# A change to a kernel

A Trainium2 kernel in Tile for eight cores. Each change is traced through the code before it is run; then its result is given, and at the end why.

## The inputs

From the reference program:

~~~python
D_MODEL = 1024
BATCH = 1
SEQ = 1024
DEPTH = 1
GRID_W = 64
CTX_LEN = 256
N_MIXERS = 2
A_HEADS = 4
A_DK = 128
A_DV = 256
N_DIR = 2
CHUNK = 64
D_FF = 2816
EPS = 1e-6
A_PROJ = 2 * A_HEADS * A_DK + A_HEADS * A_DV + D_MODEL + 2 * N_DIR * A_HEADS
N_A = sum(1 for i in range(DEPTH) if i % N_MIXERS == 0)
N_B = DEPTH - N_A
kernel_name = "hybrid_mlstm_shortconv_convglu_prefix_dit"
_drawn_inputs = setup_float32
def setup_float32(seed: int = 0) -> dict:
    key = jax.random.key(0)
    ks = jax.random.split(key, 24)
    nrm = lambda k, s, sc: jax.random.normal(k, s, jnp.float32) * sc
    D = D_MODEL
    b_i = nrm(ks[10], (N_A, N_DIR, A_HEADS), 0.1)
    b_f = jnp.linspace(3.0, 6.0, A_HEADS, dtype=jnp.float32) + nrm(ks[11], (N_A, N_DIR, A_HEADS), 0.1)
    a_b_gate = jnp.stack([b_i, b_f], axis=1).reshape(N_A, 2 * N_DIR * A_HEADS)
    return {
        "x": nrm(ks[0], (BATCH, SEQ, D), 1.0),
        "c": nrm(ks[1], (BATCH, D), 1.0),
        "ctx": nrm(ks[2], (BATCH, CTX_LEN, D), 1.0),
        "c_ctx": nrm(ks[3], (D,), 1.0),
        "w_mod": nrm(ks[4], (DEPTH, D, 6 * D), 0.5 * D ** -0.5),
        "b_mod": nrm(ks[5], (DEPTH, 6 * D), 0.02),
        "g_mix": 1.0 + nrm(ks[6], (DEPTH, D), 0.05),
        "g_ffn": 1.0 + nrm(ks[7], (DEPTH, D), 0.05),
        "a_w_in": nrm(ks[8], (N_A, D, A_PROJ), D ** -0.5),
        "a_b_gate": a_b_gate,
        "a_head_gain": 1.0 + nrm(ks[9], (N_A, A_HEADS * A_DV), 0.05),
        "a_w_out": nrm(ks[12], (N_A, A_HEADS * A_DV, D), (A_HEADS * A_DV) ** -0.5),
        "b_w_in": nrm(ks[13], (N_B, D, 3 * D), D ** -0.5),
        "b_w_conv": nrm(ks[14], (N_B, 3, D), 3 ** -0.5),
        "b_w_out": nrm(ks[15], (N_B, D, D), D ** -0.5),
        "f_w_up": nrm(ks[16], (DEPTH, D, 2 * D_FF), D ** -0.5),
        "f_w_conv": nrm(ks[17], (DEPTH, 3, D_FF), 3 ** -0.5),
        "f_b_conv": nrm(ks[18], (DEPTH, D_FF), 0.02),
        "f_w_down": nrm(ks[19], (DEPTH, D_FF, D), D_FF ** -0.5),
        "g_final": 1.0 + nrm(ks[20], (D,), 0.05),
    }
def setup_float32(seed=0):
    import zlib
    import numpy as np
    out = dict(_drawn_inputs(seed))
    spreads = {}
    factors = {'g_ffn': 3.643, 'a_head_gain': 6.609, 'f_b_conv': 8.0}
    for name, (base, spread) in spreads.items():
        noise = np.random.default_rng([zlib.crc32(name.encode()), seed]).standard_normal(out[name].shape)
        drawn = base * np.exp(spread * noise) if base else spread * noise
        out[name] = __import__('jax').numpy.asarray(drawn.astype(out[name].dtype))
    for name, factor in factors.items():
        out[name] = (out[name] * factor).astype(out[name].dtype)
    return out
def setup_inputs():
    return {k: jnp.asarray(v).astype(jnp.bfloat16) for k, v in setup_float32(0).items()}
~~~

## The kernel

This version passes the check below. Parts that the changes do not touch are left out, as marked.

~~~python
import numpy as np
import concourse.bass as bass
from concourse import mybir
from concourse.replica_groups import get_cc_xor_peer_info
BF = mybir.dt.bfloat16
F32 = mybir.dt.float32
ALU = mybir.AluOpType
ACT = mybir.ActivationFunctionType
AX = mybir.AxisListType
P = 128
D = 1024
KD = 8
DFF = 2816
NF = 22
EPS = 1e-6
GROUPS = [list(range(8))]
BIG = 1.0e30
def input_shard_spec():
    return {}
def kernel(tc, ins, outs):
    nc = tc.nc
    out = outs[0]
    pid = nc.partition_id()
# ... lines 24 to 30 left out
    w_out = ins["a_w_out"][0]
# ... lines 32 to 52 left out
    with ExitStack() as es:
# ... lines 54 to 57 left out
        es1 = ExitStack()
# ... lines 59 to 61 left out
        def psb(shape, dt=F32):
            return pp.tile(shape, dt, name="ps", tag="ps")
        def pss(shape, dt=F32):
            return pg.tile(shape, dt, name="pss", tag="pss")
        ET = mybir.EngineType
        order_a = tc.manual_schedule(engines={ET.PE, ET.DVE, ET.Activation, ET.SP})
        order_a.__enter__()
        crow = e1.tile([16, P], BF, name="crow")
# ... lines 70 to 72 left out
        wm1 = e1.tile([P, KD, 256], BF, name="wm1")
        nc.sync.dma_start(out=wm1[:], in_=w_mod[:, bass.ds(pid * 256, 256)].rearrange("(k p) c -> p k c", p=P))
        identb = cp.tile([P, P], BF, name="identb")
        nc.scalar.dma_start(out=identb[:], in_=eye_d[:])
        xl = e1.tile([P, 4, D], BF, name="xl")
        for c in range(4):
            nc.sync.dma_start(out=xl[:, c, :], in_=x[bass.ds(half * 512 + c * P, P), :])
        xc = e1.tile([P, 2, D], BF, name="xc")
        onesf = cp.tile([P, P], F32, name="onesf")
        nc.vector.memset(onesf[:], 1.0)
        nones = cp.tile([4, P], F32, name="nones")
        nc.vector.memset(nones[:], -1.0)
        onesb = cp.tile([P, P], BF, name="onesb")
        nc.vector.memset(onesb[:], 1.0)
        zf = cp.tile([P, 8], F32, name="zf")
        nc.vector.memset(zf[:], 0.0)
        lf = ep.tile([P, 2, 8], F32, name="lf")
        nc.vector.memset(lf[:], 0.0)
        off = ep.tile([P, 2, 8], F32, name="off")
        nc.vector.memset(off[:], 0.0)
        epst = cp.tile([P, 2], F32, name="epst")
        nc.vector.memset(epst[:, 0:1], D * EPS)
        nc.vector.memset(epst[:, 1:2], EPS)
        negbig = cp.tile([2, 512], F32, name="negbig")
        nc.vector.memset(negbig[:], -BIG)
        vrow2 = ep.tile([56, P], BF, name="vrow2")
        nc.scalar.dma_start(out=vrow2[0:48, :], in_=b_mod[0].rearrange("(j p) -> j p", p=P))
        nc.scalar.dma_start(out=vrow2[48:56, :], in_=ins["g_mix"][0].rearrange("(f p) -> f p", p=P))
        ctab = cp.tile([P, 4], F32, name="ctab")
        nc.gpsimd.dma_start(out=ctab[:], in_=tab_d[bass.ds(pid, 1), :].broadcast_to([P, 4]))
        bgt = ep.tile([P, 16], BF, name="bgt")
        nc.gpsimd.dma_start(out=bgt[:], in_=ins["a_b_gate"][0:1, :].broadcast_to([P, 16]))
        selt = cp.tile([2, 2, P], F32, name="selt")
        nc.gpsimd.dma_start(out=selt[:].rearrange("p a b -> p (a b)"), in_=sel_d[:])
        identf_t = cp.tile([P, P], F32, name="identf_t")
        nc.vector.tensor_copy(out=identf_t[:], in_=identb[:])
        identf = identf_t[:]
        def warm(t, n, w=512):
            for _ in range(n):
                nc.tensor.matmul(t[:, 0:w], lhsT=identb[:], rhs=wm1[:, 0:2, :].rearrange("p a b -> p (a b)")[:, 0:w], start=True, stop=True)
        cth = e1.tile([16, P], F32, name="cth")
# ... lines 114 to 116 left out
        csl = e1.tile([16, P], BF, name="csl")
# ... lines 118 to 120 left out
        scT = ep.tile([P, 2, KD], BF, name="scT")
# ... lines 122 to 126 left out
        m1c = e1.tile([P, 2, 2], F32, name="m1c")
# ... lines 128 to 130 left out
        m1 = e1.tile([4, P], F32, name="m1")
        nc.vector.tensor_copy(out=m1[:], in_=psr[:])
        m1all = e1.tile([4, 8, P], F32, name="m1all")
        with tc.collective(replica_groups=GROUPS, shared_outs=[m1all[:]], sems=1, stream="m1") as cc:
            (recv,) = cc.sems
            inc = cc.remote_dma_broadcast_einops(m1all[:], m1[:], remote_sem=recv, repeat="R p f -> S p R f")
            cc.wait_inc(recv, inc, acquire=[m1all[:]])
        wg = ep.tile([P, KD, 16], BF, name="wg")
        nc.vector.tensor_copy(out=xc[0:1, 0, 0:1], in_=m1[0:1, 0:1])
# ... lines 140 to 142 left out
        wkv = ep.tile([P, KD, 384], BF, name="wkv")
        nc.sync.dma_start(out=wkv[:, :, 0:128], in_=w_in[:, bass.ds(head * 128 + 512, 128)].rearrange("(k p) c -> p k c", p=P))
        nc.sync.dma_start(out=wkv[:, :, 128:384], in_=w_in[:, bass.ds(head * 256 + 1024, 256)].rearrange("(k p) c -> p k c", p=P))
        cstf = cp.tile([P, 4, P], F32, name="cstf")
        nc.sync.dma_start(out=cstf[:].rearrange("p a b -> p (a b)"), in_=cst_d[:])
        wq = ep.tile([P, KD, 128], BF, name="wq")
        nc.sync.dma_start(out=wq[:], in_=w_in[:, bass.ds(head * 128, 128)].rearrange("(k p) c -> p k c", p=P))
        wm2 = ep.tile([P, KD, 512], BF, name="wm2")
        nc.sync.dma_start(out=wm2[:], in_=w_mod[:, bass.ds(pid * 512 + 2048, 512)].rearrange("(k p) c -> p k c", p=P))
        wo = ep.tile([P, KD, 256], BF, name="wo")
        nc.sync.dma_start(out=wo[:], in_=w_in[:, bass.ds(head * 256 + 2048, 256)].rearrange("(k p) c -> p k c", p=P))
        gainB = ep.tile([P, 256], BF, name="gainB")
        nc.sync.dma_start(out=gainB[:], in_=ins["a_head_gain"][0:1, bass.ds(head * 256, 256)].broadcast_to([P, 256]))
        wout = wp.tile([P, KD, D], BF, name="wout")
        nc.sync.dma_start(out=wout[:, 0:4, :], in_=w_out[0:512, :].rearrange("(k p) c -> p k c", p=P))
        vrow = ep.tile([104, P], BF, name="vrow")
# ... lines 159 to 162 left out
        xo = ep.tile([P, D], BF, name="xo")
# ... lines 164 to 166 left out
        GRP = [(0, 4), (4, 8), (8, 12), (12, 16), (16, 20), (20, 22)]
        wup, wupg, wupv = [], [], []
        for gi, (a, b) in enumerate(GRP):
            wu = wp.tile([P, 2 * KD, (b - a) * P], BF, name=f"wu{gi}")
            wup.append(wu)
            wupg.append(wu[:, 0:KD, :])
            wupv.append(wu[:, KD:2 * KD, :])
        def load_up(gi):
            a, b = GRP[gi]
            nc.sync.dma_start(out=wupg[gi], in_=w_up[:, a * P:b * P].rearrange("(k p) c -> p k c", p=P))
            nc.sync.dma_start(out=wupv[gi], in_=w_up[:, DFF + a * P:DFF + b * P].rearrange("(k p) c -> p k c", p=P))
        ss = e1.tile([P, 6], F32, name="ss")
        junk = e1.tile([P, D], BF, name="junk")
        junk2 = e1.tile([P, D], BF, name="junk2")
        junk3 = e1.tile([P, D], BF, name="junk3")
        rs = e1.tile([P, 6], F32, name="rs")
        xn = e1.tile([P, 6, D], BF, name="xn")
        src = [xl[:, 0, :], xl[:, 1, :], xl[:, 2, :], xl[:, 3, :], xc[:, 0, :], xc[:, 1, :]]
        def sq_act(i):
            nc.scalar.activation(junk[:], src[i], ACT.Square, accum_out=ss[:, i:i + 1])
        def sq_dve(i):
            nc.vector.scalar_tensor_tensor(junk2[:], src[i], 1.0, src[i], ALU.mult, ALU.mult, accum_out=ss[:, i:i + 1])
        def rstd(a, b):
            nc.scalar.activation(rs[:, a:b], ss[:, a:b], ACT.Ln, bias=epst[:, 0:1])
            nc.scalar.activation(rs[:, a:b], rs[:, a:b], ACT.Exp, scale=-0.5)
        def norm(i):
            nc.vector.tensor_scalar(xn[:, i, :], src[i], rs[:, i:i + 1], 32.0, ALU.mult, ALU.mult)
        hxT = ep.tile([P, KD, 768], BF, name="hxT")
        psv2 = pss([P, 56], BF)
        nc.tensor.transpose(psv2[:], vrow2[:], identb[0:56, 0:56])
        vec2 = cp.tile([P, 56], F32, name="vec2")
        nc.vector.tensor_copy(out=vec2[:], in_=psv2[:])
        jk = pss([P, 512])
        warm(jk, 4)
        pts = [psb([P, 2, 512], BF) for _ in range(4)]
        ptc = [psb([P, 4, 256], BF) for _ in range(2)]
        def tr(c):
            for k in range(KD):
                if c < 4:
                    nc.tensor.transpose(pts[k // 2][:, k % 2, c * P:(c + 1) * P], xn[:, c, k * P:(k + 1) * P], identb[:])
                else:
                    nc.tensor.transpose(ptc[k // 4][:, k % 4, (c - 4) * P:(c - 3) * P], xn[:, c, k * P:(k + 1) * P], identb[:])
        sq_act(0)
        rstd(0, 1)
        sq_dve(1)
        norm(0)
        tr(0)
        warm(jk, 1)
        sq_act(2)
        rstd(1, 3)
        sq_dve(3)
        norm(1)
        norm(2)
        tr(1)
        warm(jk, 1)
        tr(2)
        sq_act(4)
        rstd(3, 5)
        norm(3)
        norm(4)
        tr(3)
        sq_act(5)
        rstd(5, 6)
        ps = pss([P, 8, 2, 2])
        for r in range(8):
            nc.tensor.transpose(ps[:, r, :, :].rearrange("p i j -> p (i j)"), m1all[:, r, :], identf[0:4, 0:4])
        mod1 = cp.tile([P, 16, 2], F32, name="mod1")
        nc.vector.tensor_tensor(mod1[:].rearrange("p (r j) i -> p r j i", j=2), ps[:].rearrange("p r i j -> p r j i"), vec2[:, 0:16].rearrange("p (r j) -> p r j", j=2).unsqueeze(3).to_broadcast([P, 8, 2, 2]), ALU.add)
        A1 = cp.tile([P, 2, KD], F32, name="A1")
        for i in range(2):
            nc.vector.scalar_tensor_tensor(A1[:, i, :], mod1[:, 8:16, i], 1.0, vec2[:, 48:56], ALU.add, ALU.mult)
        bgh = ep.tile([P, 4], BF, name="bgh")
        nc.vector.tensor_copy(out=bgh[:], in_=bgt[:].rearrange("p (j h) -> p j h", h=4)[:, :, bass.ds(head, 1)].rearrange("p j h -> p (j h)"))
        norm(5)
        jk3 = pss([P, 512])
        tr(4)
        tr(5)
        warm(jk3, 3)
        def ev_act(o, i, k, v):
            nc.scalar.activation(o, i, ACT.Identity, bias=mod1[:, k, v:v + 1], scale=A1[:, v, k:k + 1])
        def ev_dve(o, i, k, v):
            nc.vector.tensor_scalar(o, i, A1[:, v, k:k + 1], mod1[:, k, v:v + 1], ALU.mult, ALU.add)
        for k in range(KD):
            (ev_act if k // 2 in (0, 2) else ev_dve)(hxT[:, k, 0:512], pts[k // 2][:, k % 2, :], k, 0)
        for k in range(KD):
            (ev_act if k < 4 else ev_dve)(hxT[:, k, 512:768], ptc[k // 4][:, k % 4, :], k, 1)
        es2.close()
        e2 = es1.enter_context(tc.sbuf_pool(name="e2", bufs=1, reuse_waits="tile"))
        e3 = es1.enter_context(tc.sbuf_pool(name="e3", bufs=2, reuse_waits="tile"))
        Ks = ep.tile([P, 6, P], BF, name="Ks")
        Vs = ep.tile([P, 6, 257], BF, name="Vs")
        nc.gpsimd.memset(Vs[:, :, 256:257], 1.0)
        maskm = e2.tile([P, 2, P], BF, name="maskm")
        nc.gpsimd.tensor_copy(out=maskm[:], in_=cstf[:, 2:4, :])
        pks = {}
        def kv(i, ks=range(KD)):
            if i not in pks:
                pks[i] = psb([P, 384])
            for k in ks:
                nc.tensor.matmul(pks[i][:], lhsT=hxT[:, k, i * P:(i + 1) * P], rhs=wkv[:, k, :], start=(k == 0), stop=(k == KD - 1))
        def kv_out(i):
            nc.scalar.activation(Ks[:, i, :], pks[i][:, 0:128], ACT.Copy, scale=128.0 ** -0.5)
            nc.scalar.activation(Vs[:, i, 0:256], pks[i][:, 128:384], ACT.Copy)
        pgt = pss([P, 6, 16])
        def gates(tiles, ks):
            for q, k in enumerate(ks):
                for i in tiles:
                    nc.tensor.matmul(pgt[:, i, :], lhsT=hxT[:, k, i * P:(i + 1) * P], rhs=wg[:, k, :], start=(i == 0 and q == 0), stop=(q == KD - 1), skip_group_check=True)
        gates(range(4), (0, 2, 1, 3, 6, 4, 7, 5))
        kv(0)
        gates(range(4, 6), (4, 0, 5, 1, 6, 2, 7, 3))
        kv(1)
        gt = ep.tile([P, 6, 4], F32, name="gt")
        nc.vector.tensor_tensor(gt[:].unsqueeze(3), pgt[:].rearrange("p i (j h) -> p i j h", h=4)[:, :, :, bass.ds(head, 1)], bgh[:].unsqueeze(1).unsqueeze(3).to_broadcast([P, 6, 4, 1]), ALU.add)
        af = ep.tile([P, 6, 2], F32, name="af")
        nc.vector.scalar_tensor_tensor(af[:], gt[:, :, 2:4], -1.0, gt[:, :, 2:4], ALU.mult, ALU.max)
# ... lines 283 to 298 left out
        av = ep.tile([P, 2, 6], F32, name="av")
# ... lines 300 to 302 left out
        am = ep.tile([P, 4], F32, name="am")
        nc.vector.tensor_reduce(am[:, 0:2], av[:, :, 0:4], AX.X, ALU.max)
        nc.vector.tensor_reduce(am[:, 2:4], av[:, :, 4:6], AX.X, ALU.max)
        on_f, on_b = ctab[:, 0:1], ctab[:, 1:2]
        tmpc = ep.tile([P, 4], F32, name="tmpc")
        asel = ep.tile([P, 4], F32, name="asel")
        RG = ep.tile([P, 2, 2], F32, name="RG")
        nc.vector.tensor_copy(out=RG[:, 0, 1:2], in_=pb[:, 0, 4:5])
        nc.vector.tensor_copy(out=RG[:, 1, 1:2], in_=pb[:, 1, 0:1])
        gctx = ep.tile([P, 2], F32, name="gctx")
        nc.vector.tensor_copy(out=gctx[:], in_=pb[:, :, 7])
        nc.vector.tensor_scalar(tmpc[:], av[:, 0, 0:4], on_b, None, ALU.mult)
        nc.vector.scalar_tensor_tensor(asel[:], av[:, 1, 0:4], on_f, tmpc[:], ALU.mult, ALU.add)
        kv_out(1)
        pam = pss([4, P])
        nc.tensor.transpose(pam[:], am[:], identf)
        par = psb([2, 512])
        for c in range(4):
            nc.tensor.transpose(par[:, c * P:(c + 1) * P], av[:, :, c], identf)
        mx = ep.tile([4, 1], F32, name="mx")
        nc.vector.tensor_reduce(mx[:], pam[:], AX.X, ALU.max)
        dg = ep.tile([4, 4], F32, name="dg")
        nc.vector.tensor_scalar(dg[:], identf[0:4, 0:4], mx[:], None, ALU.mult)
        arow = e2.tile([2, 512], F32, name="arow")
        nc.vector.tensor_copy(out=arow[:], in_=par[:])
        pmx = pss([P, 4])
        nc.tensor.matmul(pmx[:], lhsT=nones[:], rhs=dg[:], start=True, stop=True)
        kv(2, range(4, 8))
        kv(3)
        kv_out(2)
        nc.vector.tensor_copy(out=RG[:, :, 0], in_=pmx[:, 0:2])
        sumr = ep.tile([P, 2], F32, name="sumr")
        tm2 = ep.tile([P, 2], F32, name="tm2")
        nc.vector.tensor_scalar(tm2[:], RG[:, 0, :], on_b, None, ALU.mult)
        nc.vector.scalar_tensor_tensor(sumr[:], RG[:, 1, :], on_f, tm2[:], ALU.mult, ALU.add)
        nR4 = ep.tile([P, 2], F32, name="nR4")
        nc.vector.tensor_scalar(nR4[:], pmx[:, 2:4], 0.0, None, ALU.min)
        sall = ep.tile([1, 8, 2], F32, name="sall")
        with tc.collective(replica_groups=GROUPS, shared_outs=[sall[:]], sems=1, stream="sc") as cc:
            (recv,) = cc.sems
            inc = cc.remote_dma_broadcast_einops(sall[:], sumr[0:1, :], remote_sem=recv, repeat="R p f -> S p R f")
            cc.wait_inc(recv, inc, acquire=[sall[:]])
        wst = ep.tile([P, 4], F32, name="wst")
        nc.scalar.activation(wst[:], asel[:], ACT.Exp, bias=sumr[:, 0:1])
        kv_out(3)
        wcx = ep.tile([P, 2, 2], F32, name="wcx")
        for d in range(2):
            nc.scalar.activation(wcx[:, d, :], av[:, d, 4:6], ACT.Exp, bias=nR4[:, d:d + 1])
        pq = psb([P, 512])
        for k in range(KD):
            nc.tensor.matmul(pq[:], lhsT=wq[:, k, :], rhs=hxT[:, k, 0:512], start=(k == 0), stop=(k == KD - 1))
        Kw = e2.tile([P, 4, P], BF, name="Kw")
        MX = e2.tile([2, 2, 512], F32, name="MX")
        for c in range(4):
            nc.vector.tensor_scalar(Kw[:, c, :], Ks[:, c, :], wst[:, c:c + 1], None, ALU.mult)
        nc.vector.tensor_tensor_scan(MX[:, 1, ::-1], arow[:, ::-1], negbig[:], -BIG, ALU.max, ALU.max)
        pkt = psb([P, 512], BF)
        for c in range(4):
            nc.tensor.transpose(pkt[:, c * P:(c + 1) * P], Ks[:, c, :], identb[:])
        pst = psb([P, 257])
        for c in range(4):
            nc.tensor.matmul(pst[:], lhsT=Kw[:, c, :], rhs=Vs[:, c, :], start=(c == 0), stop=(c == 3))
        QT = e2.tile([P, 512], BF, name="QT")
        nc.scalar.activation(QT[:], pq[:], ACT.Copy)
        Cown = e2.tile([P, 260], BF, name="Cown")
        nc.gpsimd.memset(Cown[:, 257:260], 0.0)
        nc.scalar.activation(Cown[:, 0:257], pst[:], ACT.Copy)
        Cpar = e2.tile([P, 257], BF, name="Cpar")
        with tc.collective(replica_groups=GROUPS, shared_outs=[Cpar[:]], sems=1, stream="st") as cc:
            (recv,) = cc.sems
            for arm in tc.SwitchCoreId([mybir.EngineType.Pool], n=128):
                peer = get_cc_xor_peer_info(arm.logical, 1, node_id_4=arm.node_id_4)
                cc.remote_dma(Cpar[:], Cown[:, 0:257], remote_sem=recv, pid=peer.peer_pid, routing_id=peer.peer_routing_id, dma_engine_mask=peer.peer_dma_mask)
                cc.wait_inc(recv, peer.peer_dma_mask.bit_count(), acquire=[Cpar[:]])
        nc.scalar.activation(wout[0:1, 4:5, 0:1], Cown[0:1, 0:1].unsqueeze(1), ACT.Copy)
        nc.sync.dma_start(out=wout[:, 4:8, :], in_=w_out[512:1024, :].rearrange("(k p) c -> p k c", p=P))
        load_up(0)
        load_up(1)
        Et = e2.tile([P, 2, 2560], BF, name="Et")
        def W(d, c):
            return Et[:, d, c * 512:(c + 1) * 512]
        Ein = e2.tile([P, 2, 512], BF, name="Ein")
        Qin = e2.tile([P, 2, 512], BF, name="Qin")
        pMs = {}
        def decay(d):
            for c in range(4):
                lo, hi = (c * P, 512) if d == 0 else (0, (c + 1) * P)
                nc.scalar.activation(W(d, c)[:, lo:hi], pMs[d][:, lo:hi], ACT.Exp, bias=av[:, d, c:c + 1])
        def mask(d):
            dv = Et[:, d, :].rearrange("p (c t) -> p c t", t=640)[:, :, 0:P]
            nc.vector.tensor_tensor(dv, dv, maskm[:, d, :].unsqueeze(1).to_broadcast([P, 4, P]), ALU.min)
        def bmax(d):
            pMs[d] = pss([P, 512])
            nc.tensor.matmul(pMs[d][:], lhsT=selt[:, d, :], rhs=MX[:, d, :], start=True, stop=True)
        KT = e2.tile([P, 512], BF, name="KT")
        nc.scalar.activation(KT[:], pkt[:], ACT.Copy)
        bmax(1)
        kv(4)
        nc.vector.tensor_tensor_scan(MX[:, 0, :], arow[:], negbig[:], -BIG, ALU.max, ALU.max)
        decay(1)
        partner = head * 2 + 1 - half
        sp_ = ep.tile([1, 2], F32, name="sp_")
        bcum = ep.tile([P, 2, 4], F32, name="bcum")
        nc.vector.tensor_tensor(bcum[:].rearrange("p d i -> p i d"), gt[:, 0:4, 0:2], av[:, :, 0:4].rearrange("p d i -> p i d"), ALU.subtract)
        Rce = ep.tile([P, 2], F32, name="Rce")
        nc.vector.tensor_sub(Rce[:], gctx[:], nR4[:])
        nc.vector.tensor_copy(out=sp_[:], in_=sall[:, bass.ds(partner, 1), :].rearrange("p a b -> p (a b)"))
        bmax(0)
        kv(5, range(4))
        psp = psb([P, 2])
        nc.tensor.matmul(psp[:, 0:1], lhsT=nones[0:1, :], rhs=sp_[:, 0:1], start=True, stop=True)
        nc.tensor.matmul(psp[:, 1:2], lhsT=onesf[0:1, :], rhs=sp_[:, 1:2], start=True, stop=True)
        kv(5, range(4, 8))
        po0 = psb([P, 2, 256])
        pSs = [psb([P, 512]) for _ in range(4)]
        po1 = psb([P, 2, 256])
        pos = [po0, po1]
        for c in range(4):
            nc.tensor.matmul(pSs[c][:], lhsT=KT[:, c * P:(c + 1) * P], rhs=QT[:], start=True, stop=True)
        def oproj(q):
            for c in range(2):
                for k in range(KD):
                    nc.tensor.matmul(pos[q][:, c, :], lhsT=hxT[:, k, (q * 2 + c) * P:(q * 2 + c + 1) * P], rhs=wo[:, k, :], start=(k == 0), stop=(k == KD - 1))
        oproj(0)
        oproj(1)
        sg = e2.tile([P, 4, 256], F32, name="sg")
        def sig(q):
            s_ = sg[:, 2 * q:2 * q + 2, :]
            nc.scalar.activation(s_, pos[q][:], ACT.Exp, scale=-1.0)
            nc.scalar.activation(s_, s_, ACT.Ln, bias=1.0)
            nc.scalar.activation(s_, s_, ACT.Exp, scale=-1.0)
            nc.gpsimd.tensor_tensor(s_, s_, gainB[:].unsqueeze(1).to_broadcast([P, 2, 256]), ALU.mult)
        def score(d, c):
            lo, hi = (c * P, 512) if d == 0 else (0, (c + 1) * P)
            nc.vector.scalar_tensor_tensor(W(d, c)[:, lo:hi], W(d, c)[:, lo:hi], es_[:, d, c:c + 1], pSs[c][:, lo:hi], ALU.min, ALU.mult)
        RP = ep.tile([P, 2], F32, name="RP")
        gP = ep.tile([P, 2], F32, name="gP")
        nc.vector.scalar_tensor_tensor(RP[:], ctab[:, 0:2], psp[:, 0:1], ctab[:, 2:4], ALU.mult, ALU.add)
        nc.vector.tensor_scalar(gP[:], ctab[:, 0:2], psp[:, 1:2], None, ALU.mult)
        Rm = ep.tile([P, 2], F32, name="Rm")
        nc.vector.tensor_max(Rm[:], Rce[:], RP[:])
        nR = ep.tile([P, 2], F32, name="nR")
        nc.vector.scalar_tensor_tensor(nR[:], Rm[:], -1.0, gP[:], ALU.mult, ALU.subtract)
        es_ = ep.tile([P, 2, 4], F32, name="es_")
        for d in (1, 0):
            nc.scalar.activation(es_[:, d, :], av[:, d, 0:4], ACT.Exp, bias=nR[:, d:d + 1])
        Rin = ep.tile([P, 2], F32, name="Rin")
        nc.vector.tensor_add(Rin[:], Rm[:], gP[:])
        cw = ep.tile([P, 2, 2], F32, name="cw")
        nc.vector.tensor_sub(cw[:, 0, :], Rce[:], Rm[:])
        nc.vector.tensor_sub(cw[:, 1, :], RP[:], Rm[:])
        kv_out(4)
        decay(0)
        kv_out(5)
        for d in range(2):
            nc.scalar.activation(Ein[:, d, :], pMs[d][:], ACT.Exp, bias=Rin[:, d:d + 1])
        nc.scalar.activation(cw[:], cw[:], ACT.Exp)
        sig(0)
        mask(1)
        score(1, 0)
        Kcw = e2.tile([P, 2, 2, P], BF, name="Kcw")
        def kcw(c2):
            for d in range(2):
                nc.vector.tensor_scalar(Kcw[:, d, c2, :], Ks[:, 4 + c2, :], wcx[:, d, c2:c2 + 1], None, ALU.mult)
        score(1, 1)
        score(1, 2)
        score(1, 3)
        kcw(0)
        mask(0)
        score(0, 0)
        kcw(1)
        for d in range(2):
            nc.vector.tensor_scalar(Ein[:, d, :], Ein[:, d, :], 1.0, None, ALU.min)
            nc.gpsimd.tensor_tensor(Qin[:, d, :], Ein[:, d, :], QT[:], ALU.mult)
        score(0, 1)
        Cctx = e2.tile([P, 2, 257], F32, name="Cctx")
        pcx = [psb([P, 257]) for _ in range(2)]
        for d in range(2):
            for c in range(2):
                nc.tensor.matmul(pcx[d][:], lhsT=Kcw[:, d, c, :], rhs=Vs[:, 4 + c, :], start=(c == 0), stop=(c == 1))
            nc.scalar.activation(Cctx[:, d, :], pcx[d][:], ACT.Copy, scale=cw[:, 0, d:d + 1])
        sig(1)
        psm2 = pss([P, 4])
        for j in range(4):
            for k in range(KD):
                nc.tensor.matmul(psm2[:, j:j + 1], lhsT=wm2[:, k, j * P:(j + 1) * P], rhs=scT[:, 0, k:k + 1], start=(k == 0), stop=(k == KD - 1))
        m2c = ep.tile([P, 4], F32, name="m2c")
        nc.vector.tensor_copy(out=m2c[:], in_=psm2[:])
        psr2 = pss([4, P])
        nc.tensor.transpose(psr2[:], m2c[:], identf)
        m2 = ep.tile([4, P], F32, name="m2")
        nc.vector.tensor_copy(out=m2[:], in_=psr2[:])
        m2all = ep.tile([4, 8, P], F32, name="m2all")
        with tc.collective(replica_groups=GROUPS, shared_outs=[m2all[:]], sems=1, stream="m2") as cc:
            (recv,) = cc.sems
            inc = cc.remote_dma_broadcast_einops(m2all[:], m2[:], remote_sem=recv, repeat="R p f -> S p R f")
            cc.wait_inc(recv, inc, acquire=[m2all[:]])
        Cin = e2.tile([P, 2, 257], BF, name="Cin")
        for d in range(2):
            nc.vector.scalar_tensor_tensor(Cin[:, d, :], Cpar[:], cw[:, 1, d:d + 1], Cctx[:, d, :], ALU.mult, ALU.add)
        pfl = pss([P, 2, 4, 2])
        for d in range(2):
            for c in range(4):
                nc.tensor.transpose(pfl[:, d, c, :], MX[:, d, c * P:(c + 1) * P], identf[0:2, 0:2])
        flo = ep.tile([P, 2, 4], F32, name="flo")
# ... lines 508 to 511 left out
        den = ep.tile([P, 4, 2], F32, name="den")
        hs = ep.tile([P, 4], F32, name="hs")
        yp = e2.tile([P, 4, 256], BF, name="yp")
        yall = e2.tile([64, 8, 256], BF, name="yall")
        pns, pds, hhs, hts = {}, {}, {}, {}
        def pv(j):
            pds[j] = pss([P, 2])
            pns[j] = psb([P, 2, 256])
            for d in range(2):
                ws = [(W(d, c)[:, j * P:(j + 1) * P], Vs[:, c, :]) for c in (range(0, j + 1) if d == 0 else range(j, 4))]
                ws.append((Qin[:, d, j * P:(j + 1) * P], Cin[:, d, :]))
                for q, (w_, v_) in enumerate(ws):
                    nc.tensor.matmul(pds[j][:, d:d + 1], lhsT=w_, rhs=v_[:, 256:257], start=(q == 0), stop=(q == len(ws) - 1))
            for d in range(2):
                ws = [(W(d, c)[:, j * P:(j + 1) * P], Vs[:, c, :]) for c in (range(0, j + 1) if d == 0 else range(j, 4))]
                ws.append((Qin[:, d, j * P:(j + 1) * P], Cin[:, d, :]))
                for q, (w_, v_) in enumerate(ws):
                    nc.tensor.matmul(pns[j][:, d, :], lhsT=w_, rhs=v_[:, 0:256], start=(q == 0), stop=(q == len(ws) - 1))
        def r_den(j):
            nc.vector.tensor_tensor(den[:, j, :], pds[j][:], flo[:, :, j], ALU.max)
            nc.vector.scalar_tensor_tensor(den[:, j, :], pds[j][:], -1.0, den[:, j, :], ALU.mult, ALU.max)
            nc.vector.reciprocal(den[:, j, :], den[:, j, :])
            hts[j] = e3.tile([P, 256], F32, name="ht")
            nc.scalar.activation(hts[j][:], pns[j][:, 0, :], ACT.Copy, scale=den[:, j, 0:1])
        def r_h(j):
            hhs[j] = e3.tile([P, 256], F32, name="hh")
            nc.vector.scalar_tensor_tensor(hhs[j][:], pns[j][:, 1, :], den[:, j, 1:2], hts[j][:], ALU.mult, ALU.add)
            nc.scalar.activation(hts[j][:], hhs[j][:], ACT.Square, accum_out=hs[:, j:j + 1])
            nc.scalar.activation(hs[:, j:j + 1], hs[:, j:j + 1], ACT.Ln, scale=1.0 / 256, bias=epst[:, 1:2])
            nc.scalar.activation(hs[:, j:j + 1], hs[:, j:j + 1], ACT.Exp, scale=-0.5)
        def r_y(j):
            nc.vector.scalar_tensor_tensor(yp[:, j, :], hhs[j][:], hs[:, j:j + 1], sg[:, j, :], ALU.mult, ALU.mult)
        pv(0)
        score(0, 2)
        pv(1)
        r_den(0)
        score(0, 3)
        pv(2)
        r_den(1)
        r_h(0)
        pv(3)
        r_den(2)
        r_h(1)
        r_y(0)
        r_den(3)
        r_h(2)
        r_y(1)
        r_h(3)
        r_y(2)
        r_y(3)
        pxo = psb([P, KD, P], BF)
        for k in range(KD):
            nc.tensor.transpose(pxo[:, k, :], xo[:, k * P:(k + 1) * P], identb[:])
        psv = pss([P, 104], BF)
        nc.tensor.transpose(psv[:], vrow[:], identb[0:104, 0:104])
        pm2 = pss([P, 32])
        for r in range(8):
            nc.tensor.transpose(pm2[:, r * 4:(r + 1) * 4], m2all[:, r, :], identf[0:4, 0:4])
        jk2 = psb([P, 512])
        for _ in range(12):
            nc.tensor.matmul(jk2[:], lhsT=identb[:], rhs=QT[:], start=True, stop=True)
        with tc.collective(replica_groups=GROUPS, shared_outs=[yall[:]], sems=1, stream="y") as cc:
            (recv,) = cc.sems
            tot = 0
            for rho in range(8):
                j, r = rho // 2, rho % 2
                tot += cc.remote_dma_broadcast_einops(yall[rho * 8:(rho + 1) * 8, :, :], yp[r * 64:(r + 1) * 64, j, :], remote_sem=recv, rearrange="R (S w) c -> S w R c")
            cc.wait_inc(recv, tot, acquire=[yall[:]])
        vec = cp.tile([P, 104], F32, name="vec")
        mod2 = cp.tile([P, 32], F32, name="mod2")
        A2 = cp.tile([P, KD], F32, name="A2")
        gf = cp.tile([P, KD], F32, name="gf")
        xoT = cp.tile([P, KD, P], BF, name="xoT")
# ... lines 585 to 593 left out
        ypT = cp.tile([P, KD, P], BF, name="ypT")
        for hp in range(2):
# ... lines 596 to 603 left out
            else:
                nc.scalar.activation(ypT[:, 4:8, :], pyt[:], ACT.Copy)
        order_a.__exit__(None, None, None)
        es1.close()
        fp = es.enter_context(tc.sbuf_pool(name="fp", bufs=1, reuse_waits="tile"))
        fw = es.enter_context(tc.sbuf_pool(name="fw", bufs=2, reuse_waits="tile"))
        wdn = fp.tile([P, NF, D], BF, name="wdn")
        for a in range(0, NF, 4):
            b = min(NF, a + 4)
            nc.sync.dma_start(out=wdn[:, a:b, :], in_=w_dn[a * P:b * P, :].rearrange("(k p) c -> p k c", p=P))
        order_b = tc.manual_schedule(engines={ET.PE, ET.DVE, ET.Activation})
        order_b.__enter__()
        x1 = fp.tile([P, KD, P], F32, name="x1")
        xa = fp.tile([P, KD, P], BF, name="xa")
        sq = fp.tile([P, KD, P], BF, name="sq")
        pss2 = psb([P, P])
        for n in range(KD):
            py = psb([P, P])
            for kc in range(KD):
                nc.tensor.matmul(py[:], lhsT=wout[:, kc, n * P:(n + 1) * P], rhs=ypT[:, kc, :], start=(kc == 0), stop=(kc == KD - 1))
            nc.vector.scalar_tensor_tensor(x1[:, n, :], py[:], mod2[:, n:n + 1], xoT[:, n, :], ALU.mult, ALU.add)
            nc.scalar.activation(sq[:, n, :], x1[:, n, :], ACT.Square)
            nc.vector.tensor_scalar(xa[:, n, :], x1[:, n, :], A2[:, n:n + 1], None, ALU.mult)
            if n:
                nc.tensor.matmul(pss2[:], lhsT=onesb[:], rhs=sq[:, n - 1, :], start=(n == 1), stop=False)
        nc.tensor.matmul(pss2[:], lhsT=onesb[:], rhs=sq[:, KD - 1, :], start=False, stop=True)
        rst = fp.tile([P, P], F32, name="rst")
        rstb = fp.tile([P, P], BF, name="rstb")
        nc.scalar.activation(rst[:], pss2[:], ACT.Ln, bias=epst[:, 0:1])
        nc.scalar.activation(rstb[:], rst[:], ACT.Exp, scale=-0.5)
        h2 = fp.tile([P, KD, P], BF, name="h2")
        for n in range(0, KD, 2):
            t = fw.tile([P, 2, P], BF, name="h2t")
            nc.vector.tensor_tensor(t[:], xa[:, n:n + 2, :], rstb[:].unsqueeze(1).to_broadcast([P, 2, P]), ALU.mult)
            nc.vector.tensor_scalar(h2[:, n, :], t[:, 0, :], mod2[:, 8 + n:9 + n], None, ALU.add)
            nc.scalar.activation(h2[:, n + 1, :], t[:, 1, :], ACT.Identity, bias=mod2[:, 9 + n:10 + n])
        u = fp.tile([P, NF, P], BF, name="u")
        for gi, (a, b) in enumerate(GRP):
            nj = b - a
            pgate = psb([P, 4, P])
            pval = psb([P, 4, P])
            def up(pt_, w_, jj, k):
                first = k == 0 and (jj == 0 or gi)
                nc.tensor.matmul(pt_[:, jj, :], lhsT=w_[:, k, jj * P:(jj + 1) * P], rhs=h2[:, k, :], start=bool(first), stop=(k == KD - 1), skip_group_check=(gi == 0))
            if gi == 0:
                for k in range(KD):
                    for jj in range(nj):
                        up(pgate, wupg[gi], jj, k)
                    for jj in range(nj):
                        up(pval, wupv[gi], jj, k)
            else:
                for jj in range(nj):
                    for k in range(KD):
                        up(pgate, wupg[gi], jj, k)
                for jj in range(nj):
                    for k in range(KD):
                        up(pval, wupv[gi], jj, k)
            cv = fw.tile([P, 4, P], F32, name="cv")
            for jj in range(nj):
                f = a + jj
                nc.scalar.activation(cv[:, jj, :], pgate[:, jj, :], ACT.Identity, bias=vec[:, 66 + f:67 + f], scale=vec[:, 22 + f:23 + f])
            for jj in range(nj):
                f = a + jj
                nc.vector.scalar_tensor_tensor(cv[:, jj, 8:128], pgate[:, jj, 0:120], vec[:, f:f + 1], cv[:, jj, 8:128], ALU.mult, ALU.add)
                nc.vector.scalar_tensor_tensor(cv[:, jj, 0:120], pgate[:, jj, 8:128], vec[:, 44 + f:45 + f], cv[:, jj, 0:120], ALU.mult, ALU.add)
            sl = fw.tile([P, 4, P], BF, name="sl")
            nc.scalar.activation(sl[:, 0:nj, :], cv[:, 0:nj, :], ACT.Silu)
            nc.vector.tensor_tensor(u[:, a:b, :], pval[:, 0:nj, :], sl[:, 0:nj, :], ALU.mult)
        nc.scalar.preload_act_table_set("natural_log_exp_and_others")
        x2 = x1
        sq2 = fp.tile([P, KD, P], BF, name="sq2")
        oT = fp.tile([P, KD, P], BF, name="oT")
        ov = out[0].rearrange("(h r k w) d -> h r w k d", h=2, r=8, k=8)
        NB = 12
        pfs = [psb([P, 2, P]) for _ in range(4)]
        for ns in (range(0, 4), range(4, 8)):
            for f in range(NB):
                for n in ns:
                    nc.tensor.matmul(pfs[n // 2][:, n % 2, :], lhsT=wdn[:, f, n * P:(n + 1) * P], rhs=u[:, f, :], start=(f == 0 and n % 2 == 0), stop=False, skip_group_check=True)
        prows = [pss([64, 1]) for _ in range(2)]
        pots = [psb([64, D], BF) for _ in range(2)]
        def dn_mm(hf, n):
            ts = slice(hf * 64, (hf + 1) * 64)
            pf = pfs[n // 2]
            for f in range(NB, NF):
                nc.tensor.matmul(pf[:, n % 2, ts], lhsT=wdn[:, f, n * P:(n + 1) * P], rhs=u[:, f, ts], start=False, stop=(f == NF - 1), skip_group_check=True)
        def dn_ev(hf, n):
            ts = slice(hf * 64, (hf + 1) * 64)
            pf = pfs[n // 2]
            nc.vector.scalar_tensor_tensor(x2[:, n, ts], pf[:, n % 2, ts], mod2[:, 24 + n:25 + n], x1[:, n, ts], ALU.mult, ALU.add)
            nc.scalar.activation(sq2[:, n, ts], x2[:, n, ts], ACT.Square)
            nc.vector.tensor_scalar(oT[:, n, ts], x2[:, n, ts], gf[:, n:n + 1], None, ALU.mult)
        def dn_tr(hf, n):
            ts = slice(hf * 64, (hf + 1) * 64)
            nc.tensor.transpose(pots[hf][:, n * P:(n + 1) * P], oT[:, n, ts], identb[:])
            nc.tensor.matmul(prows[hf][:], lhsT=sq2[:, n, ts], rhs=onesb[:, 0:1], start=(n == 0), stop=(n == KD - 1))
        def dn_out(hf):
            prow, pot = prows[hf], pots[hf]
            rst3 = fp.tile([64, 1], F32, name=f"rst3{hf}")
# ... lines 703 to 707 left out
            with tc.collective(replica_groups=GROUPS, shared_outs=[oall[:, 1:8, :]], sems=1, stream=f"o{hf}") as cc:
                (recv,) = cc.sems
                for arm in tc.SwitchCoreId([mybir.EngineType.Pool], n=128):
# ... lines 711 to 714 left out
                    else:
                        cc.wait_entry_barrier(synchronizes=[])
                        tot = sum(get_cc_xor_peer_info(arm.logical + k, k, node_id_4=arm.node_id_4).peer_dma_mask.bit_count() for k in range(1, 8))
                        cc.wait_inc(recv, tot, acquire=[oall[:, 1:8, :]])
            for r in range(8):
                nc.sync.dma_start(out=ov[hf, r], in_=oall[r * 8:(r + 1) * 8, :, :])
        LAG = 4
# ... lines 722 to 737 left out
~~~

## The check

Each version is built for the chip and then run in the instruction-level simulator with its race detector on. The run must end, and the outputs must be finite and agree with the reference within bounds. A version can fail by a data race, a semaphore race, a deadlock, NaN or inf, wrong values, a read of memory that it has not written, or a refusal by the build. The simulator fills memory that was never written with NaN and refuses most reads of bytes that still belong to an earlier tile. Tile gives a tile its slot at its first write; tiles of one tag take their slots in the order in which the code first writes them, while other ready work may be reordered; a deadlock over slots is found when the kernel is built.

## Change 1, to the kernel above

~~~diff
--- before.py
+++ after.py
@@ -214,22 +214,20 @@
         warm(jk, 1)
         sq_act(2)
         rstd(1, 3)
-        sq_dve(3)
         norm(1)
         norm(2)
         tr(1)
-        warm(jk, 1)
-        tr(2)
-        sq_act(4)
-        rstd(3, 5)
-        norm(3)
-        norm(4)
-        tr(3)
-        sq_act(5)
-        rstd(5, 6)
+        sq_act(3)
+        rstd(3, 4)
+        sq_dve(4)
         ps = pss([P, 8, 2, 2])
         for r in range(8):
             nc.tensor.transpose(ps[:, r, :, :].rearrange("p i j -> p (i j)"), m1all[:, r, :], identf[0:4, 0:4])
+        tr(2)
+        norm(3)
+        tr(3)
+        sq_act(5)
+        rstd(4, 6)
         mod1 = cp.tile([P, 16, 2], F32, name="mod1")
         nc.vector.tensor_tensor(mod1[:].rearrange("p (r j) i -> p r j i", j=2), ps[:].rearrange("p r i j -> p r j i"), vec2[:, 0:16].rearrange("p (r j) -> p r j", j=2).unsqueeze(3).to_broadcast([P, 8, 2, 2]), ALU.add)
         A1 = cp.tile([P, 2, KD], F32, name="A1")
@@ -237,6 +235,7 @@
             nc.vector.scalar_tensor_tensor(A1[:, i, :], mod1[:, 8:16, i], 1.0, vec2[:, 48:56], ALU.add, ALU.mult)
         bgh = ep.tile([P, 4], BF, name="bgh")
         nc.vector.tensor_copy(out=bgh[:], in_=bgt[:].rearrange("p (j h) -> p j h", h=4)[:, :, bass.ds(head, 1)].rearrange("p j h -> p (j h)"))
+        norm(4)
         norm(5)
         jk3 = pss([P, 512])
         tr(4)
@@ -323,13 +322,10 @@
         nc.vector.tensor_reduce(mx[:], pam[:], AX.X, ALU.max)
         dg = ep.tile([4, 4], F32, name="dg")
         nc.vector.tensor_scalar(dg[:], identf[0:4, 0:4], mx[:], None, ALU.mult)
-        arow = e2.tile([2, 512], F32, name="arow")
-        nc.vector.tensor_copy(out=arow[:], in_=par[:])
         pmx = pss([P, 4])
         nc.tensor.matmul(pmx[:], lhsT=nones[:], rhs=dg[:], start=True, stop=True)
         kv(2, range(4, 8))
         kv(3)
-        kv_out(2)
         nc.vector.tensor_copy(out=RG[:, :, 0], in_=pmx[:, 0:2])
         sumr = ep.tile([P, 2], F32, name="sumr")
         tm2 = ep.tile([P, 2], F32, name="tm2")
@@ -344,40 +340,31 @@
             cc.wait_inc(recv, inc, acquire=[sall[:]])
         wst = ep.tile([P, 4], F32, name="wst")
         nc.scalar.activation(wst[:], asel[:], ACT.Exp, bias=sumr[:, 0:1])
+        nc.vector.tensor_copy(out=wout[0:1, 4:5, 0:1], in_=sumr[0:1, 0:1].unsqueeze(1))
+        nc.sync.dma_start(out=wout[:, 4:8, :], in_=w_out[512:1024, :].rearrange("(k p) c -> p k c", p=P))
+        arow = e2.tile([2, 512], F32, name="arow")
+        nc.vector.tensor_copy(out=arow[:], in_=par[:])
+        kv_out(2)
         kv_out(3)
         wcx = ep.tile([P, 2, 2], F32, name="wcx")
         for d in range(2):
             nc.scalar.activation(wcx[:, d, :], av[:, d, 4:6], ACT.Exp, bias=nR4[:, d:d + 1])
         pq = psb([P, 512])
+        pkt = psb([P, 512], BF)
         for k in range(KD):
             nc.tensor.matmul(pq[:], lhsT=wq[:, k, :], rhs=hxT[:, k, 0:512], start=(k == 0), stop=(k == KD - 1))
+        for c in range(4):
+            nc.tensor.transpose(pkt[:, c * P:(c + 1) * P], Ks[:, c, :], identb[:])
         Kw = e2.tile([P, 4, P], BF, name="Kw")
         MX = e2.tile([2, 2, 512], F32, name="MX")
+        nc.vector.tensor_tensor_scan(MX[:, 1, ::-1], arow[:, ::-1], negbig[:], -BIG, ALU.max, ALU.max)
         for c in range(4):
             nc.vector.tensor_scalar(Kw[:, c, :], Ks[:, c, :], wst[:, c:c + 1], None, ALU.mult)
-        nc.vector.tensor_tensor_scan(MX[:, 1, ::-1], arow[:, ::-1], negbig[:], -BIG, ALU.max, ALU.max)
-        pkt = psb([P, 512], BF)
-        for c in range(4):
-            nc.tensor.transpose(pkt[:, c * P:(c + 1) * P], Ks[:, c, :], identb[:])
         pst = psb([P, 257])
-        for c in range(4):
-            nc.tensor.matmul(pst[:], lhsT=Kw[:, c, :], rhs=Vs[:, c, :], start=(c == 0), stop=(c == 3))
         QT = e2.tile([P, 512], BF, name="QT")
         nc.scalar.activation(QT[:], pq[:], ACT.Copy)
-        Cown = e2.tile([P, 260], BF, name="Cown")
-        nc.gpsimd.memset(Cown[:, 257:260], 0.0)
-        nc.scalar.activation(Cown[:, 0:257], pst[:], ACT.Copy)
-        Cpar = e2.tile([P, 257], BF, name="Cpar")
-        with tc.collective(replica_groups=GROUPS, shared_outs=[Cpar[:]], sems=1, stream="st") as cc:
-            (recv,) = cc.sems
-            for arm in tc.SwitchCoreId([mybir.EngineType.Pool], n=128):
-                peer = get_cc_xor_peer_info(arm.logical, 1, node_id_4=arm.node_id_4)
-                cc.remote_dma(Cpar[:], Cown[:, 0:257], remote_sem=recv, pid=peer.peer_pid, routing_id=peer.peer_routing_id, dma_engine_mask=peer.peer_dma_mask)
-                cc.wait_inc(recv, peer.peer_dma_mask.bit_count(), acquire=[Cpar[:]])
-        nc.scalar.activation(wout[0:1, 4:5, 0:1], Cown[0:1, 0:1].unsqueeze(1), ACT.Copy)
-        nc.sync.dma_start(out=wout[:, 4:8, :], in_=w_out[512:1024, :].rearrange("(k p) c -> p k c", p=P))
-        load_up(0)
-        load_up(1)
+        KT = e2.tile([P, 512], BF, name="KT")
+        nc.scalar.activation(KT[:], pkt[:], ACT.Copy)
         Et = e2.tile([P, 2, 2560], BF, name="Et")
         def W(d, c):
             return Et[:, d, c * 512:(c + 1) * 512]
@@ -394,12 +381,12 @@
         def bmax(d):
             pMs[d] = pss([P, 512])
             nc.tensor.matmul(pMs[d][:], lhsT=selt[:, d, :], rhs=MX[:, d, :], start=True, stop=True)
-        KT = e2.tile([P, 512], BF, name="KT")
-        nc.scalar.activation(KT[:], pkt[:], ACT.Copy)
         bmax(1)
-        kv(4)
         nc.vector.tensor_tensor_scan(MX[:, 0, :], arow[:], negbig[:], -BIG, ALU.max, ALU.max)
-        decay(1)
+        for c in range(4):
+            nc.tensor.matmul(pst[:], lhsT=Kw[:, c, :], rhs=Vs[:, c, :], start=(c == 0), stop=(c == 3))
+        Cown = e2.tile([P, 260], BF, name="Cown")
+        nc.gpsimd.memset(Cown[:, 257:260], 0.0)
         partner = head * 2 + 1 - half
         sp_ = ep.tile([1, 2], F32, name="sp_")
         bcum = ep.tile([P, 2, 4], F32, name="bcum")
@@ -407,18 +394,30 @@
         Rce = ep.tile([P, 2], F32, name="Rce")
         nc.vector.tensor_sub(Rce[:], gctx[:], nR4[:])
         nc.vector.tensor_copy(out=sp_[:], in_=sall[:, bass.ds(partner, 1), :].rearrange("p a b -> p (a b)"))
-        bmax(0)
-        kv(5, range(4))
         psp = psb([P, 2])
         nc.tensor.matmul(psp[:, 0:1], lhsT=nones[0:1, :], rhs=sp_[:, 0:1], start=True, stop=True)
         nc.tensor.matmul(psp[:, 1:2], lhsT=onesf[0:1, :], rhs=sp_[:, 1:2], start=True, stop=True)
-        kv(5, range(4, 8))
+        pSs = [psb([P, 512]) for _ in range(4)]
+        for c in range(4):
+            nc.tensor.matmul(pSs[c][:], lhsT=KT[:, c * P:(c + 1) * P], rhs=QT[:], start=True, stop=True)
+        decay(1)
+        nc.scalar.activation(Cown[:, 0:257], pst[:], ACT.Copy)
+        Cpar = e2.tile([P, 257], BF, name="Cpar")
+        with tc.collective(replica_groups=GROUPS, shared_outs=[Cpar[:]], sems=1, stream="st") as cc:
+            (recv,) = cc.sems
+            for arm in tc.SwitchCoreId([mybir.EngineType.Pool], n=128):
+                peer = get_cc_xor_peer_info(arm.logical, 1, node_id_4=arm.node_id_4)
+                cc.remote_dma(Cpar[:], Cown[:, 0:257], remote_sem=recv, pid=peer.peer_pid, routing_id=peer.peer_routing_id, dma_engine_mask=peer.peer_dma_mask)
+                cc.wait_inc(recv, peer.peer_dma_mask.bit_count(), acquire=[Cpar[:]])
+        nc.scalar.activation(wupg[0][0:1, 0:1, 0:1], Cown[0:1, 0:1].unsqueeze(1), ACT.Copy)
+        load_up(0)
+        load_up(1)
+        bmax(0)
+        kv(4)
+        kv(5)
         po0 = psb([P, 2, 256])
-        pSs = [psb([P, 512]) for _ in range(4)]
         po1 = psb([P, 2, 256])
         pos = [po0, po1]
-        for c in range(4):
-            nc.tensor.matmul(pSs[c][:], lhsT=KT[:, c * P:(c + 1) * P], rhs=QT[:], start=True, stop=True)
         def oproj(q):
             for c in range(2):
                 for k in range(KD):
@@ -460,21 +459,23 @@
         sig(0)
         mask(1)
         score(1, 0)
+        score(1, 1)
         Kcw = e2.tile([P, 2, 2, P], BF, name="Kcw")
         def kcw(c2):
             for d in range(2):
                 nc.vector.tensor_scalar(Kcw[:, d, c2, :], Ks[:, 4 + c2, :], wcx[:, d, c2:c2 + 1], None, ALU.mult)
-        score(1, 1)
         score(1, 2)
         score(1, 3)
         kcw(0)
         mask(0)
         score(0, 0)
+        score(0, 1)
         kcw(1)
+        score(0, 2)
+        score(0, 3)
         for d in range(2):
             nc.vector.tensor_scalar(Ein[:, d, :], Ein[:, d, :], 1.0, None, ALU.min)
             nc.gpsimd.tensor_tensor(Qin[:, d, :], Ein[:, d, :], QT[:], ALU.mult)
-        score(0, 1)
         Cctx = e2.tile([P, 2, 257], F32, name="Cctx")
         pcx = [psb([P, 257]) for _ in range(2)]
         for d in range(2):
@@ -542,10 +543,8 @@
         def r_y(j):
             nc.vector.scalar_tensor_tensor(yp[:, j, :], hhs[j][:], hs[:, j:j + 1], sg[:, j, :], ALU.mult, ALU.mult)
         pv(0)
-        score(0, 2)
         pv(1)
         r_den(0)
-        score(0, 3)
         pv(2)
         r_den(1)
         r_h(0)
@@ -555,8 +554,8 @@
         r_y(0)
         r_den(3)
         r_h(2)
+        r_h(3)
         r_y(1)
-        r_h(3)
         r_y(2)
         r_y(3)
         pxo = psb([P, KD, P], BF)
@@ -624,9 +623,13 @@
             nc.vector.scalar_tensor_tensor(x1[:, n, :], py[:], mod2[:, n:n + 1], xoT[:, n, :], ALU.mult, ALU.add)
             nc.scalar.activation(sq[:, n, :], x1[:, n, :], ACT.Square)
             nc.vector.tensor_scalar(xa[:, n, :], x1[:, n, :], A2[:, n:n + 1], None, ALU.mult)
-            if n:
-                nc.tensor.matmul(pss2[:], lhsT=onesb[:], rhs=sq[:, n - 1, :], start=(n == 1), stop=False)
-        nc.tensor.matmul(pss2[:], lhsT=onesb[:], rhs=sq[:, KD - 1, :], start=False, stop=True)
+            if n > 1:
+                nc.tensor.matmul(pss2[:], lhsT=onesb[:], rhs=sq[:, n - 2, :], start=(n == 2), stop=False)
+        for n in (KD - 2, KD - 1):
+            nc.tensor.matmul(pss2[:], lhsT=onesb[:], rhs=sq[:, n, :], start=False, stop=(n == KD - 1))
+        jk4 = pss([P, 512])
+        for _ in range(5):
+            nc.tensor.matmul(jk4[:], lhsT=identb[:], rhs=wout[:, 0, 0:512], start=True, stop=True)
         rst = fp.tile([P, P], F32, name="rst")
         rstb = fp.tile([P, P], BF, name="rstb")
         nc.scalar.activation(rst[:], pss2[:], ACT.Ln, bias=epst[:, 0:1])
@@ -665,6 +668,8 @@
             for jj in range(nj):
                 f = a + jj
                 nc.vector.scalar_tensor_tensor(cv[:, jj, 8:128], pgate[:, jj, 0:120], vec[:, f:f + 1], cv[:, jj, 8:128], ALU.mult, ALU.add)
+            for jj in range(nj):
+                f = a + jj
                 nc.vector.scalar_tensor_tensor(cv[:, jj, 0:120], pgate[:, jj, 8:128], vec[:, 44 + f:45 + f], cv[:, jj, 0:120], ALU.mult, ALU.add)
             sl = fw.tile([P, 4, P], BF, name="sl")
             nc.scalar.activation(sl[:, 0:nj, :], cv[:, 0:nj, :], ACT.Silu)
~~~

### Trace

1. Hunks in order.
 - Norm phase: tile 3 moves to ACT and tile 4 to DVE. The `rstd` ranges and the place of the `ps` transposes (tag "pss") change.
 - `norm(4)` moves next to `norm(5)`.
 - `arow` and `kv_out(2)` move later.
 - The `wout[:, 4:8, :]` load is gated by a DVE copy of `sumr`. `pkt` and `KT` move up, and the MX[1] scan goes before `Kw`.
 - The pst matmuls, `Cown` and the "st" collective move down. The `load_up` gate becomes an ACT write into `wupg[0]`. `pSs` goes before `kv(4)`, `kv(5)` and `po0` (tag "ps").
 - Scores (0,1), (0,2) and (0,3) move up. `r_h(3)` moves before `r_y(1)` (pool e3, "hh").
 - `pss2` lags by two, and filler matmuls go into `jk4` (tag "pss").
 - The conv loop is split in two.

2. Norm phase: does every `ss` column have a writer before its `rstd`? Column 0 is ACT, then `rstd(0, 1)`. Columns 1 (DVE) and 2 (ACT) precede `rstd(1, 3)`, column 3 (ACT) precedes `rstd(3, 4)`, and columns 4 (DVE) and 5 (ACT) precede `rstd(4, 6)`. `norm(3)` follows `rstd(3, 4)`; `norm(4)` and `norm(5)` follow `rstd(4, 6)`; each `tr` follows its norm. On PE the `ps` transposes now wait for `m1all` ahead of `tr(2)`, and m1 needs nothing from `tr(2)`. `psv2` has been read into `vec2`, so `jk` and `ps` fit two "pss" slots. All six columns are covered.

3. New gates. `wout[0:1, 4:5, 0:1]` and `sumr[0:1, 0:1].unsqueeze(1)` are both [1,1,1]; a DVE write of bf16 SBUF from fp32 is legal. `sumr` is written by `scalar_tensor_tensor(sumr[:], ...)` earlier on DVE. The following DMA overwrites the marker, and Tile tracks that write-after-write. `wupg[0][0:1, 0:1, 0:1]` reads `Cown`, which the ACT copy from `pst` has just filled; `load_up(0)` then overwrites the element. Shapes and writers agree.

4. "ps" slots. `pts` and `ptc` are six tiles written before any is released, so at least six slots exist. Around `pst` the live tiles are at most pks2, par, pks3, pq, pkt and pst, six. The ACT and DVE readers that free the earlier ones (`kv_out(2)`, `kv_out(3)`, `arow`) depend on PE work that precedes `pst`.
 Then psp and pSs0 to pSs3 come: with pst that is six, after QT and KT release pq and pkt. Could pSs3 wait on a later PE instruction? `nc.scalar.activation(QT[:], pq[:], ACT.Copy)` and the KT copy need only pq and pkt.
 `kv(4)` and `kv(5)` take the slots of pst and psp, whichever is free first: pst's is free after the Cown copy, which follows `decay(1)`, whose `bmax(1)` is earlier on PE. `kv(5)` takes psp's slot after RP and gP on DVE, which need no later PE result. `po0` waits for `kv_out(4)` and `po1` for `kv_out(5)`; ACT's `decay(0)` between them needs `bmax(0)`, already issued before `kv(4)`. No cycle follows with six slots.

5. MX and the collective. `bmax(1)` reads MX[1], whose scan precedes `Kw` and follows the new `arow` copy. `bmax(0)` follows the MX[0] scan. Cown columns 0:257 are written before `cc.remote_dma(Cpar[:], Cown[:, 0:257], ...)`, and columns 257:260 by the Pool memset. No input of `Cown` waits on a Pool result of the "st" block: it comes from pst, Kw, wst and sumr. `Cpar` is read only in Cin, after `acquire=[Cpar[:]]`.

6. Scores. Each `score(0, c)` reads W(0, c) after `decay(0)` and `mask(0)`, with `es_` written earlier; all four now precede `pv(0)`. `pv` reads the same W values as before, so the values agree.

7. The epilogue of heads. Does moving `r_h(3)` fit the buffers? The pool is `e3 = es1.enter_context(tc.sbuf_pool(name="e3", bufs=2, reuse_waits="tile"))`. Each `r_h(j)` does `hhs[j] = e3.tile([P, 256], F32, name="hh")`, four tiles of one tag in two slots. The first writer of each is the DVE `scalar_tensor_tensor(hhs[j][:], pns[j][:, 1, :], ...)`, and the last reader is `r_y(j)`, also DVE: `yp[:, j, :], hhs[j][:], hs[:, j:j + 1], sg[:, j, :]`.
 By hand, with the new DVE order:
 - `r_h(0)`: hh0 takes slot A.
 - `r_h(1)`: hh1 takes slot B.
 - `r_y(0)`: the last read of hh0; A becomes free.
 - `r_den(3)`, then `r_h(2)`: hh2 takes A. Live are hh1 (B) and hh2 (A).
 - `r_h(3)`: hh3 needs a slot. A is held until `r_y(2)` and B until `r_y(1)`.
 - `r_y(1)` stands next on the same DVE order, after the instruction that is waiting for it.
 In the old order `r_y(1)` came before `r_h(3)`, so B was free.

8. Can the scheduler move `r_y(1)` forward? `order_a = tc.manual_schedule(engines={ET.PE, ET.DVE, ET.Activation, ET.SP})` is entered at the top and left only at `order_a.__exit__(None, None, None)`, after ypT. DVE is in the set, so the written order binds both instructions. No other engine's work can release B: ACT's Square of hh1 is a reader, but `r_y(1)` remains. The wait is on a later instruction of the same ordered engine.

9. Is "ht" hit as well? ht3 is first written in `r_den(3)`; ht0 was last used in `r_h(0)` and ht1 in `r_h(1)`, both before. Only "hh" is short.

10. Remaining hunks. `pss2`: n = 2 starts with sq[0], n = 7 adds sq[5], then sq[6] and sq[7] with stop on the last; eight terms. `jk4` is a [P,512] fp32 tile, 2 KiB, one PSUM bank, in line with the Trainium skill's PSUM page; it reads `wout[:, 0, 0:512]`, already loaded and used. The conv split keeps each element's order: tap 0 before tap 2 for each jj. The body of `dn_out` is partly left out, and this change does not touch it.

11. Forecast: one fault stands, in step 7, and it holds on every schedule since the two DVE instructions are ordered by the manual schedule. `r_h(3)` wants a third live "hh" tile from a two-slot tag while the reader that frees one stands behind it, so the cycle over slots should be found when the kernel is built, before any simulation.

Verdict before the run: it deadlocks (chance of passing: 3 in 100).

### Result

The version deadlocked.

~~~text
concourse.bass_interp.DeadlockException: Deadlock detected!
Tile hh_1153 (needed by I-1154, InstTensorScalarPtr from kernel.py::539) is waiting for a slot of tag 'hh' (without tag= or offset=, a tile's tag is its name) of pool 'e3' (bufs=2); all of that tag's slots are held by hh_1137, hh_1148.
If the tiles on a line above must be live at the same time, raise bufs= for their tag or give some of them another tag.
Core 0, ins I-1155, InstActivation from kernel.py::540 deadlocked waiting for instruction I-1154, InstTensorScalarPtr from kernel.py::539 to complete in instruction I-1155
Core 0, ins I-1156, InstActivation from kernel.py::541 deadlocked waiting for instruction I-1155, InstActivation from kernel.py::540 to complete in instruction I-1156
Core 0, ins I-1157, InstActivation from kernel.py::542 deadlocked waiting for instruction I-1156, InstActivation from kernel.py::541 to complete in instruction I-1157
Core 0, ins I-1158, InstTensorScalarPtr from kernel.py::544 deadlocked waiting for instruction I-1154, InstTensorScalarPtr from kernel.py::539 to start in instruction I-1158
Core 0, ins I-1159, InstTensorScalarPtr from kernel.py::544 deadlocked waiting for instruction I-1158, InstTensorScalarPtr from kernel.py::544 to start in instruction I-1159
Core 0, ins I-1160, InstTensorScalarPtr from kernel.py::544 deadlocked waiting for instruction I-1157, InstActivation from kernel.py::542 to complete in instruction I-1160
Core 0, ins I-1160, InstTensorScalarPtr from kernel.py::544 deadlocked waiting for instruction I-1154, InstTensorScalarPtr from kernel.py::539 to complete in instruction I-1160
Core 0, ins I-1160, InstTensorScalarPtr from kernel.py::544 deadlocked waiting for instruction I-1159, InstTensorScalarPtr from kernel.py::544 to start in instruction I-1160
Core 0, ins I-1199, InstRemoteDMABroadcastHostgenTriggerAnt from kernel.py::577 deadlocked waiting for instruction I-1158, InstTensorScalarPtr from kernel.py::544 to complete in instruction I-1199
[cut]
~~~

## Trying a fix

Step 7 of the trace already found this fault. The message's hh_1153 is hh3, needed by I-1154, the DVE write in r_h(3). Its holders hh_1137 and hh_1148 are hh1 and hh2, and I-1158 on line 544 is r_y(1), which waits for I-1154 to start. Putting r_y(1) back ahead of r_h(3) releases hh1.

~~~diff
--- before.py
+++ after.py
@@ -555,6 +555,6 @@
         r_den(3)
         r_h(2)
+        r_y(1)
         r_h(3)
-        r_y(1)
         r_y(2)
         r_y(3)
~~~

With r_y(1) ahead of r_h(3), hh1 has had its last read when hh3 is first written, so two slots suffice, as in the passing version. No tile or byte is added. The remaining risk is what this deadlock hid: the gate into wupg[0], and the lagged pss2 with jk4. Hand counts of the printed tiles show no cycle, but left-out lines could hold one. Chance of passing: 84 in 100.

The patched version passed the check.

The run confirms that two "hh" slots suffice once `r_y(1)` frees one ahead of `r_h(3)`. The patch cures the fault and keeps every other hunk; it gives up only the earlier place of `r_h(3)`. Giving "hh" a third slot is another way to break the cycle; whether SBUF has room for it rests on left-out lines. The other hunks passed together, none tested alone, and the patched version was not run on a chip.

## Why change 1 failed

The rule is Tile's: a tag has `bufs` slots, a tile takes one at its first write, and the slot is free only after the last use of the tile that holds it. Before the change, the written DVE order kept this safe, because each `r_y(j)` stood ahead of `r_h(j + 2)`.

The build stops while the instructions are being ordered, so no program exists and nothing reaches a chip.

The trace in hindsight. The forecast was right, by the true cause. Step 7 decided it, with step 8 closing the escape that `r_y(1)` could be moved forward. Step 2's "two "pss" slots" rested on the left-out opening of that pool, and step 4 on the unprinted first half of `kv(2)`. Step 4's count of at least six "ps" slots is not shown either: ACT can evict `pts[0]` before `tr(4)` runs, and the opening of that pool is left out. The patched version keeps all the other edits, so its pass settles the doubts of steps 2 to 6 and 10 as far as the check goes. It bears out step 9 too: "ht" still has two slots there, and its order of first writes and last uses is that of the failing version.

To carry over. When a change under a manual schedule moves a tile's first write ahead of the last use of an older tile of the same tag, on the same engine or on another one whose last use waits for that write, count the tiles of that tag live at that write against `bufs`.
